# A change to a kernel

A Trainium2 kernel in Tile. Each change is traced through the code before it is run; then its result is given, and at the end why.

## The inputs

From the reference program:

~~~python
D_MODEL = 1024
BATCH = 1
SEQ = 256
DEPTH = 1
ATTN_HEADS = 8
HEAD_DIM = 64
ATTN_W = ATTN_HEADS * HEAD_DIM
MOBA_BLOCK = 256
MOBA_TOPK = 3
Q_CHUNK = 64
POOL_GROUPS = 4
POOL_GROUP_W = 128
POOL_W = POOL_GROUPS * POOL_GROUP_W
POOL_WINDOWS = (2, 4, 8, 16)
NUM_BUCKETS = 32
MAX_DISTANCE = 128
D_FF = 2816
CONV_W = 3
EPS = 1e-6
IN_W = 3 * ATTN_W + POOL_W + 2 * D_MODEL
DEPTH_2 = 2
D_MIX = D_MODEL
SB_WIDTH = D_MIX // 2
CONV_WIDTH = D_MIX - SB_WIDTH
SB_HEAD_DIM = 64
SB_HEADS = SB_WIDTH // SB_HEAD_DIM
CONV_K = 3
Q_BLOCK = 128
D_FF_2 = 7 * D_MODEL // 2
N_EXPERTS = 8
TOP_K = 2
D_PLE = 256
N_DENSE = (DEPTH_2 + 1) // 2
N_MOE = DEPTH_2 // 2
D_IN_PROJ = 3 * SB_WIDTH + 3 * CONV_WIDTH
_drawn_inputs = setup_inputs
def setup_inputs(seed=0):
    out = dict(first_inputs(seed))
    for name, value in second_inputs(seed + 1).items():
        if name != "x":
            out[name + "_2"] = value
    return out
def setup_inputs(seed=0):
    import zlib
    import numpy as np
    out = dict(_drawn_inputs(seed))
    spreads = {}
    factors = {'norm1_g': 8.0,
     'q_norm_g': 8.0,
     'k_norm_g': 8.0,
     'rel_bias': 6.17,
     'pool_scale': 6.363,
     'w_branch_attn': 3.144,
     'norm2_g': 4.312,
     'conv_b': 8.0,
     'q_norm_g_2': 4.929,
     'k_norm_g_2': 7.608,
     'conv_b_2': 2.678,
     'conv_out_g_2': 3.207,
     'ple_norm_g_2': 47.318,
     'attn_out_g_2': 4.669,
     'ffn_norm_g_2': 3.96}
    for name, (base, spread) in spreads.items():
        noise = np.random.default_rng([zlib.crc32(name.encode()), seed]).standard_normal(out[name].shape)
        drawn = base * np.exp(spread * noise) if base else spread * noise
        out[name] = __import__('jax').numpy.asarray(drawn.astype(out[name].dtype))
    for name, factor in factors.items():
        out[name] = (out[name] * factor).astype(out[name].dtype)
    return out
~~~

## The kernel

This version passes the check below. Parts that the changes do not touch are left out, as marked.

~~~python
import math
from contextlib import ExitStack, contextmanager
import numpy as np
import concourse.bass as bass
import concourse.tile as tile
from concourse import mybir
from concourse._compat import with_exitstack
F32 = mybir.dt.float32
F32R = mybir.dt.float32r
BF = mybir.dt.bfloat16
I32 = mybir.dt.int32
AF = mybir.ActivationFunctionType
OP = mybir.AluOpType
AX = mybir.AxisListType
PSUM = bass.MemoryType.PSUM
S = 256
D = 1024
H = 8
HD = 64
EPS = 1e-6
NEG = -1e30
BIG = 3e38
DFF1 = 2816
DFF2 = 3584
NE = 8
BUCKETS = 32
WINDOWS = (2, 4, 8, 16)
def _bucket(dist):
    n = np.maximum(dist, 0)
    exact = BUCKETS // 2
    nf = np.maximum(n, 1).astype(np.float32)
    large = exact + (np.log(nf / np.float32(exact)) / np.float32(math.log(128 / exact))
                     * np.float32(BUCKETS - exact)).astype(np.int32)
    return np.where(n < exact, n, np.minimum(large, BUCKETS - 1))
# ... lines 35 to 58 left out
def _onehot():
    dist = 255 - np.arange(384)
    oh = (np.arange(BUCKETS)[:, None] == _bucket(dist)[None, :]).astype(np.float32)
    mask = np.where(dist < 0, NEG, 0.0).astype(np.float32)[None, :]
    return np.ascontiguousarray(np.concatenate([oh, mask], axis=0))
_VECS = ["c", "ada_b", "norm1_g", "norm2_g", "q_norm_g", "k_norm_g", "pool_scale", "conv_w", "conv_b",
         "mix_norm_g_2", "q_norm_g_2", "k_norm_g_2", "conv_w_2", "conv_b_2", "attn_out_g_2",
         "conv_out_g_2", "ffn_norm_g_2", "ple_norm_g_2"]
def _vec_rows(name, a):
    if name.startswith(("q_norm", "k_norm")):
        a = np.concatenate([a, a], axis=-1)
    return a.reshape(-1, 128)
class Slices:
    def __init__(self, t, parts):
        self.parts, at = {}, 0
        for tag, size, bufs in parts:
            self.parts[tag] = [t[:, at + i * size:at + (i + 1) * size] for i in range(bufs)]
            at += size * bufs
    def tile(self, shape, dtype, name, tag, bufs=1):
        t = self.parts[tag].pop(0)
        self.parts[tag].append(t)
        return t if len(shape) == 2 else t.rearrange("p (a b) -> p a b", a=shape[1])
@with_exitstack
def kernel_body(ctx: ExitStack, tc: tile.TileContext, d, vat, cat, out, upto=99):
    nc = tc.nc
    act, dve, pe = nc.scalar, nc.vector, nc.tensor
    cp = ctx.enter_context(tc.tile_pool(name="cp", bufs=1))
    wp = ctx.enter_context(tc.tile_pool(name="wp", bufs=1))
    xp = ctx.enter_context(tc.tile_pool(name="xp", bufs=1))
    sp = ctx.enter_context(tc.tile_pool(name="sp", bufs=2))
    psum = {}
    @contextmanager
    def stage(name, bufs=1, **banks):
        with tc.tile_pool(name=name, bufs=bufs, reuse_waits="tile") as p, \
                tc.tile_pool(name="p" + name, bufs=1, space=PSUM, reuse_waits="tile") as q:
            psum.update(pool=q, bufs=banks)
            yield p
    def bank(tag, name="pt"):
        return psum["pool"].tile([128, 2, 256], F32, name=name, tag=tag, bufs=psum["bufs"][tag])
    def flat(t):
        return t.rearrange("p a b -> p (a b)")
    def rows(w):
        return w.rearrange("(k p) n -> p k n", p=128)
    raws = [wp, wp, wp]
    turn = [0]
    def load(src, pieces=1, columns=1, also=None):
        _, a, b = src.shape
        pool = raws[turn[0] % len(raws)]
        turn[0] += 1
        t = pool.tile([128, 4096], F32, name="raw", tag="raw", bufs=sum(p is pool for p in raws))
        v = t[:, :a * b].rearrange("p (a b) -> p a b", a=a)
        for i in range(0, a, a // pieces):
            for j in range(0, b, b // columns):
                ks, cs = slice(i, i + a // pieces), slice(j, j + b // columns)
                nc.sync.dma_start(v[:, ks, cs], src[:, ks, cs])
        if also is not None:
            _, c, e = also.shape
            w = t[:, a * b:a * b + c * e].rearrange("p (a b) -> p a b", a=c)
            nc.sync.dma_start(w, also)
            return v, w
        return v
    fillers = []
    def split(v, bufs=5, direct=False, eng=dve):
        if fillers:
            fillers.pop(0)()
        _, a, b = v.shape
        if direct:
            w = wp.tile([128, 1024], F32, name="wraw", tag="wlo", bufs=bufs)
            w = w[:, :a * b].rearrange("p (a b) -> p a b", a=a)
            nc.sync.dma_start(w, v)
            v = w
        hi = wp.tile([128, 1024], F32R, name="whi", tag="whi", bufs=bufs)
        lo = wp.tile([128, 1024], F32R, name="wlo", tag="wlo", bufs=bufs)
        hv = hi[:, :a * b].rearrange("p (a b) -> p a b", a=a)
        lv = lo[:, :a * b].rearrange("p (a b) -> p a b", a=a)
        act.activation(hv, v, AF.Copy)
        eng.tensor_sub(lv, v, hv.bitcast(F32))
        return hv, lv
# ... lines 137 to 139 left out
    def no_table():
        table.update(name=None, load=None, uses=[])
# ... lines 142 to 154 left out
    def mm(o, a, b, start, stop):
        pe.matmul(o, a, b, start=start, stop=stop, skip_group_check=True)
    def mm3(o, ah, al, bh, bl, start, stop):
        mm(o, ah, bh, start, False)
        mm(o, ah, bl, False, False)
        mm(o, al, bh, False, stop)
    def pair(shape, tag, pool=None, bufs=1):
        pool = pool or xp
        return (pool.tile(shape, F32R, name=tag + "h", tag=tag + "h", bufs=bufs),
                pool.tile(shape, F32R, name=tag + "l", tag=tag + "l", bufs=bufs))
    def to_pair(hi, lo, src):
        act.activation(hi, src, AF.Copy)
        dve.tensor_sub(lo, src, hi.bitcast(F32))
    def col(name, i):
        o = vat[name] + i
        return vec[:, o:o + 1]
    def cst(name):
        o, n = cat[name]
        return ct[:, o:o + n]
    def bc2(t):
        return t[:, None, :].to_broadcast([128, 2, 256])
    norms = [None, 512]
    def inv_sqrt(src, n, w, add=None):
        pool, width = norms
        y = pool.tile([128, width], F32, name="ry", tag="ry", bufs=2)[:, :w]
        q = pool.tile([128, width], F32, name="rq", tag="rq", bufs=2)[:, :w]
# ... lines 181 to 186 left out
        fn(y, y, AF.Exp, scale=-0.5)
# ... lines 188 to 194 left out
    def squares(eng=dve, n=4, apart=False):
        st = []
        def add(src):
            add.n += 1
            if not st or apart and add.n == n:
                tag = "sqt" if st else "sqa"
                st.append(sp.tile([128, 2, 256], F32, name=tag, tag=tag, bufs=1 + len(st)))
                act.activation(st[-1], src, AF.Square)
                return
            sq = sp.tile([128, 2, 256], F32, name="sqt", tag="sqt")
            act.activation(sq, src, AF.Square)
            eng.tensor_add(st[0], st[0], sq)
        add.parts, add.n = st, 0
        return add
    def rstd(sq, n, both=False):
        o = bank("mm")[:, 0]
        if len(sq.parts) == 1:
            acc = sq.parts[0]
            dve.tensor_add(acc[:, 0], acc[:, 0], acc[:, 1])
            pe.matmul(o, cst("ones"), acc[:, 0], start=True, stop=True)
        else:
            for i in range(4):
                mm(o, cst("ones"), sq.parts[i // 2][:, i % 2], i == 0, i == 3)
        r = inv_sqrt(o, n, 256)
        return (r, o) if both else r
    def feed(gain, apart=False):
        sq = squares(nc.gpsimd, apart=apart)
        x = pair([128, 8, 256], "x")
        def f(j):
            for k in (2 * j, 2 * j + 1):
                g = col(*gain(k))
                act.activation(x[0][:, k], h[:, k], AF.Copy, scale=g)
                dve.scalar_tensor_tensor(x[1][:, k], h[:, k], g, x[0][:, k].bitcast(F32),
                                         op0=OP.mult, op1=OP.subtract)
            sq(h[:, 2 * j:2 * j + 2])
        f.x, f.sq = x, sq
        return f
    def presplit(r, n, eng=dve):
        return r, [split(r[:, 2 * i:2 * i + 2], eng=eng) for i in range(n)]
    def gemm_rows(r, x, mid=None):
        r, units = r
        ps = [bank("mm") for _ in range(2)]
        for u in range(4):
            wh, wl = units[u] if u < len(units) else split(r[:, 2 * u:2 * u + 2])
            for k in (2 * u, 2 * u + 1):
                for c in range(4):
                    cs = slice(c * 128, (c + 1) * 128)
                    mm3(ps[c // 2][:, c % 2], wh[:, k % 2, cs], wl[:, k % 2, cs], x[0][:, k], x[1][:, k],
                        start=(c % 2 == 0 and k == 0), stop=(k == 7))
        if mid:
            mid()
        return ps
    def gemm(r, x, ev, before_last=None, mid=None, tag="mm", two=2):
        _, nk, n = r.shape
        step = min(n // 128, 8 // nk)
        p = None
        for c in range(n // 128):
            if c % step == 0:
                wh, wl = split(r[:, :, c * 128:(c + step) * 128])
                if before_last and c + step == n // 128:
                    before_last()
            if c % two == 0:
                p = bank(tag)
            cs = slice(c % step * 128, (c % step + 1) * 128)
            for k in range(nk):
                mm3(p[:, c % two], wh[:, k, cs], wl[:, k, cs], x[0][:, k], x[1][:, k],
                    start=(c % two == 0 and k == 0), stop=(k == nk - 1))
            if c % two == two - 1:
                if c < two and mid:
                    mid()
                ev(c // two, p)
    def gemm_v(r, x, ev):
        for hf in range(2):
            p = bank("mm")
            for kh in range(2):
                wh, wl = split(r[:, 4 * kh:4 * kh + 4, hf * 256:(hf + 1) * 256])
                for t in range(2):
                    ts = slice(t * 128, (t + 1) * 128)
                    for kk in range(4):
                        k = 4 * kh + kk
                        mm(p[:, t], x[0][:, k, ts], wh[:, kk], t == 0 and k == 0, False)
                        mm(p[:, t], x[0][:, k, ts], wl[:, kk], False, False)
                        mm(p[:, t], x[1][:, k, ts], wh[:, kk], False, k == 7)
            ev(hf, p)
    def block(w, b, width=512):
        return load(w[:, :, b * width:(b + 1) * width])
    ct = cp.tile([128, d["cst"].shape[1]], F32, name="ct")
    vec = cp.tile([128, d["vecs"].shape[1]], F32, name="vec")
    h = cp.tile([128, 8, 256], F32, name="h")
    nc.sync.dma_start(vec, d["vecs"])
    nc.sync.dma_start(h, d["xT"])
    nc.sync.dma_start(ct, d["cst"])
    ident = cst("ident")
    sc = cp.tile([128, 8], F32, name="sc")
    c8 = vec[:, vat["c"]:vat["c"] + 8]
    fn(sc, c8, AF.Exp, scale=-1.0)
    dve.tensor_scalar(sc, sc, 1.0, None, op0=OP.add)
    dve.reciprocal(sc, sc)
    dve.tensor_mul(sc, sc, c8)
    mod = cp.tile([128, 48], F32, name="mod")
    gm = cp.tile([128, 8], F32, name="gm")
    eps = cp.tile([128, 1], F32, name="eps")
    dve.memset(eps, EPS)
    qg = cp.tile([128, 3], F32, name="qg")
    dve.tensor_scalar(qg[:, 0:1], col("q_norm_g", 0), HD ** -0.5, None, op0=OP.mult)
    dve.tensor_scalar(qg[:, 1:3], vec[:, vat["q_norm_g_2"]:vat["q_norm_g_2"] + 2], HD ** -0.5, None,
                      op0=OP.mult)
    ada_w = rows(d["ada_w"][0])
    def modulation(part, pool, tag="acc", size=1024):
        st = {}
        def step(k):
            if k == 0:
                st["acc"] = pool.tile([128, size], F32, name="acc", tag=tag, bufs=1)[:, :1024]
            if k % 4 == 0:
                st["r"] = load(ada_w[:, k:k + 4, part * 1024:(part + 1) * 1024], pieces=2)
            acc, c = st["acc"], sc[:, k:k + 1]
            if k == 0:
                dve.tensor_scalar(acc, st["r"][:, 0], c, None, op0=OP.mult)
            else:
                dve.scalar_tensor_tensor(acc, st["r"][:, k % 4], c, acc, op0=OP.mult, op1=OP.add)
        def last():
            p = bank("mm")
            for j in range(8):
                mm(p[:, 0, j:j + 1], st["acc"][:, j * 128:(j + 1) * 128], cst("ones")[:, 0:1], j == 0, True)
            o = part * 8
            dve.tensor_add(mod[:, o:o + 8], p[:, 0, :8], vec[:, vat["ada_b"] + o:vat["ada_b"] + o + 8])
        return [lambda k=k: step(k) for k in range(8)], last
    def modulate_along(parts, pool, every=1):
        for part in parts:
            steps, last = modulation(part, pool)
            for f in steps + [lambda: None] * 2 + [last]:
                fillers.extend([f] + [lambda: None] * (every - 1))
    def m_col(i, k):
        return mod[:, i * 8 + k:i * 8 + k + 1]
    def gains(norm, i, k=0, n=8):
        v, o = vat[norm] + k, (i + 1) * 8 + k
        dve.scalar_tensor_tensor(gm[:, k:k + n], mod[:, o:o + n], 1.0, vec[:, v:v + n], op0=OP.add, op1=OP.mult)
    def add_gated(i):
        def f(j, p):
            for n in range(2):
                k = 2 * j + n
                dve.scalar_tensor_tensor(h[:, k], p[:, n], m_col(i, k), h[:, k],
                                         op0=OP.mult, op1=OP.add)
        return f
    def add_h(j, p):
        dve.tensor_add(h[:, 2 * j:2 * j + 2], h[:, 2 * j:2 * j + 2], p)
    def head_norm(dst, gain, add):
        def f(j, p):
            sq = norms[0].tile([128, 512], F32, name="hsq", tag="rq", bufs=2)
            act.activation(sq, flat(p), AF.Square)
            pn = bank("acc")
            pe.matmul(flat(pn), cst("blk"), sq, start=True, stop=True)
            r = inv_sqrt(flat(pn), HD, 512, add=add)
            dve.scalar_tensor_tensor(dst[:, 2 * j:2 * j + 2], p, gain,
                                     r.rearrange("p (a b) -> p a b", a=2), op0=OP.mult, op1=OP.mult)
        return f
    def weighted_v(po, rs, hd, vt, wt):
        vs = slice(hd * 64, hd * 64 + 64)
        n = hd // 2 % 2
        mm(po[rs, n], vt[:, 0, vs], wt[:, :256], n == 0, False)
        mm(po[rs, n, 128:], vt[:, 1, vs], wt[:, 256:], False, True)
    def ffn(w1, w3, w2, dff, x, gate_up, finish, fp, first, before_last):
# ... lines 357 to 359 left out
        def down(i, g, r2):
            last = i == nh - 1
            ws = [split(r2[:, kk:kk + 1]) for kk in range(2)]
            if last:
                before_last()
            for n in range(8):
                for kk in range(2):
                    c = slice(n * 128, (n + 1) * 128)
                    wh, wl = ws[kk]
                    mm3(accs[n // 2][:, n % 2], wh[:, 0, c], wl[:, 0, c], g[0][:, kk], g[1][:, kk],
                        start=(i == 0 and n % 2 == 0 and kk == 0), stop=(last and kk == 1))
                if last and n % 2:
                    finish(n // 2, accs[n // 2])
        i = 0
        for o in range(0, dff, 512):
            w = min(512, dff - o)
            r1 = None if i == 0 else load(w1[:, :, o:o + w])
            r3 = load(w3[:, :, o:o + w])
            ups = gemm_rows(first, x) if i == 0 else []
            for hf in range(w // 256):
                cs = slice(hf * 256, (hf + 1) * 256)
                g = pair([128, 2, 256], "g", fp, bufs=4)
                banks = [ups.pop(0)] if ups else []
                if not banks:
                    gemm(r1[:, :, cs], x, lambda j, p: banks.append(p))
                gemm(r3[:, :, cs], x, lambda j, p: banks.append(p))
                gate_up(i, banks[0], banks[1], g)
                if hf == 0:
                    r2 = load(w2[:, o // 128:(o + w) // 128])
                todo.append((i, g, r2[:, 2 * hf:2 * hf + 2]))
                i += 1
                if len(todo) > 2:
                    down(*todo.pop(0))
        while todo:
            down(*todo.pop(0))
    with stage("b1", po=1, acc=3, mm=4) as bp:
        norms[:] = bp, 512
        sq = squares()
        for j in range(4):
            sq(h[:, 2 * j:2 * j + 2])
        r1 = bp.tile([128, 256], F32, name="r1", tag="wsum", bufs=2)
        dve.tensor_copy(r1, rstd(sq, D))
        w_in = rows(d["w_in"][0])
        x = pair([128, 8, 256], "x")
        xn = bp.tile([128, 8, 256], F32, name="xn", tag="ga")
        qn = bp.tile([128, 4, 256], F32, name="qn")
        kn = bp.tile([128, 4, 256], F32, name="kn")
        vt = bp.tile([128, 2, 512], F32, name="vt")
        sums = bp.tile([128, 4, 512], F32, name="sums", tag="gp")
        def half_modulation(part, hf):
            at = part * 1024 + hf * 512
            r = load(ada_w[:, :, at:at + 512], pieces=4)
            acc = [sums[:, 2 * (1 - part) + i] for i in range(2)]
            for k in range(8):
                a = acc[k % 2]
                if k < 2:
                    dve.tensor_scalar(a, r[:, k], sc[:, k:k + 1], None, op0=OP.mult)
                else:
                    dve.scalar_tensor_tensor(a, r[:, k], sc[:, k:k + 1], a, op0=OP.mult, op1=OP.add)
            p = flat(bank("acc"))
            for i in range(2):
                for j in range(4):
                    mm(p[:, j:j + 1], acc[i][:, j * 128:j * 128 + 128], cst("ones")[:, 0:1],
                       i == 0 and j == 0, i == 1)
            o = part * 8 + hf * 4
            dve.tensor_add(mod[:, o:o + 4], p[:, :4], vec[:, vat["ada_b"] + o:vat["ada_b"] + o + 4])
        ps = [[bank("mm") for _ in range(2)] for _ in range(2)]
        for hf in range(2):
            half_modulation(1, hf)
            gains("norm1_g", 0, 4 * hf, 4)
            half_modulation(0, hf)
            for k in range(4 * hf, 4 * hf + 4):
                dve.scalar_tensor_tensor(xn[:, k], h[:, k], gm[:, k:k + 1], r1, op0=OP.mult, op1=OP.mult)
                act.activation(x[0][:, k], xn[:, k], AF.Identity, bias=m_col(0, k))
                dve.scalar_tensor_tensor(x[1][:, k], xn[:, k], m_col(0, k), x[0][:, k].bitcast(F32),
                                         op0=OP.add, op1=OP.subtract)
            r = load(w_in[:, 4 * hf:4 * hf + 4, :1024], pieces=2)
            for u in range(2):
                for b in range(2):
                    wh, wl = split(r[:, 2 * u:2 * u + 2, b * 512:(b + 1) * 512], eng=(nc.gpsimd, dve)[hf])
                    for kk in range(2):
                        k = 4 * hf + 2 * u + kk
                        for c in range(4):
                            cs = slice(c * 128, (c + 1) * 128)
                            mm3(ps[b][c // 2][:, c % 2], wh[:, kk, cs], wl[:, kk, cs], x[0][:, k], x[1][:, k],
                                start=(c % 2 == 0 and k == 0), stop=(k == 7))
        rb = bp.tile([BUCKETS + 1, H], F32, name="rb")
        oh = bp.tile([BUCKETS + 1, 384], F32, name="ohb", tag="wt", bufs=2)
        dve.memset(rb[BUCKETS:BUCKETS + 1], 1.0)
        nc.gpsimd.dma_start(rb[:BUCKETS], d["rel_bias"])
        nc.gpsimd.dma_start(oh, d["onehot"])
        nxt = {}
        for j in range(2):
            head_norm(qn, qg[:, 0:1], None)(j, ps[0][j])
        for j in range(2):
            head_norm(kn, col("k_norm_g", 0), None)(j, ps[1][j])
        skew = nc.dram_tensor("skew", [H, 384], F32, kind="Internal").ap()
        pb = flat(bank("acc"))
        pe.matmul(pb[:H, :384], rb, oh, start=True, stop=True)
        brow = bp.tile([H, 384], F32, name="brow", tag="lg", bufs=2)
        act.activation(brow, pb[:H, :384], AF.Copy)
        nc.gpsimd.dma_start(skew, brow)
        bias = bp.tile([128, H, 256], F32, name="bias")
        nc.gpsimd.dma_start(bias, bass.AP(tensor=skew.tensor, offset=skew.offset,
                                          ap=[[1, 128], [384, H], [1, 256]]))
        modulate_along((2, 3, 4), bp)
        gemm_v(block(w_in, 2), x,
               lambda hf, p: act.activation(vt[:, :, hf * 256:(hf + 1) * 256], p, AF.Copy))
        for i in range(4):
            pf = bank("acc")
            pe.matmul(pf, cst("flip"), bias[:, 2 * i:2 * i + 2], start=True, stop=True)
            act.activation(bias[:, 2 * i:2 * i + 2], pf, AF.Copy)
        at = pair([128, 4, 256], "at", bp)
        parts = ((0, slice(0, 128), slice(128, 256)), (1, slice(128, 384), slice(0, 256)))
        for c in range(4):
            if c % 2 == 0:
                po = bank("po")
            for e in range(2):
                hd = 2 * c + e
                rs = slice(64 * e, 64 * e + 64)
                pl = flat(bank("acc"))
                mm(pl[:, :128], qn[rs, c, :128], kn[rs, c, :128], True, True)
                mm(pl[:, 128:384], qn[rs, c, 128:], kn[rs, c, :], False, True)
                lg = bp.tile([128, 384], F32, name="lg", tag="lg", bufs=2)
                nm = sp.tile([128, 2], F32, name="nm", tag="nm")
                sm = sp.tile([128, 2], F32, name="sm", tag="sm")
                for i, cs, bs in parts:
                    dve.tensor_add(lg[:, cs], pl[:, cs], bias[:, hd, bs])
                    dve.tensor_reduce(nm[:, i:i + 1], lg[:, cs], axis=AX.X, op=OP.max, negate=True)
                    fn(lg[:, cs], lg[:, cs], AF.Exp, bias=nm[:, i:i + 1],
                                   accum_out=sm[:, i:i + 1])
                dve.reciprocal(sm, sm)
                for i, cs, bs in parts:
                    act.activation(lg[:, cs], lg[:, cs], AF.Copy, scale=sm[:, i:i + 1])
                pp = flat(bank("acc"))
                for i in range(3):
                    pe.transpose(pp[:, i * 128:(i + 1) * 128], lg[:, i * 128:(i + 1) * 128], ident)
                wt = bp.tile([128, 384], F32, name="wt", tag="wt", bufs=2)
                act.activation(wt, pp[:, :384], AF.Copy)
                weighted_v(po, rs, hd, vt, wt)
            to_pair(at[0][:, c], at[1][:, c], po[:, c % 2])
        pq = pair([128, 4, 256], "pq", bp)
        pin = bp.tile([128, 4, 256], F32, name="pin")
        gemm(block(w_in, 3), x,
             lambda j, p: act.activation(pin[:, 2 * j:2 * j + 2], p, AF.Copy))
        plh, pll = split(load(d["pool_w"][0].rearrange("g c d -> c g d")))
        for g, win in enumerate(WINDOWS):
            src = pin[:, g]
            cur, step = src, 1
            while step < win:
                nx = bp.tile([128, 256], F32, name="wsum", tag="wsum", bufs=2)
                nc.gpsimd.tensor_add(nx[:, step:], cur[:, step:], cur[:, :256 - step])
                nc.gpsimd.tensor_copy(nx[:, :step], cur[:, :step])
                cur, step = nx, 2 * step
            df = bp.tile([128, 256], F32, name="pdf", tag="lg", bufs=2)
            pd = pair([128, 256], "pd", bp)
            e = win - 1
            nc.gpsimd.tensor_mul(df[:, :e], cur[:, :e], cst("icnt")[:, :e])
            nc.gpsimd.tensor_sub(df[:, :e], df[:, :e], src[:, :e])
            dve.scalar_tensor_tensor(df[:, e:], cur[:, e:], 1.0 / win, src[:, e:],
                                     op0=OP.mult, op1=OP.subtract)
            to_pair(pd[0], pd[1], df)
            pg = bank("acc")
            mm3(pg[:, 0], plh[:, g], pll[:, g], pd[0], pd[1], True, True)
            act.activation(df, pg[:, 0], AF.Copy, scale=col("pool_scale", g))
            to_pair(pq[0][:, g], pq[1][:, g], df)
        ga = bp.tile([128, 8, 256], F32, name="ga", tag="ga")
        gp = bp.tile([128, 8, 256], F32, name="gp", tag="gp")
        for b in range(4):
            g, o = (ga, 4 * b) if b < 2 else (gp, 4 * (b - 2))
            gemm(block(w_in, 4 + b), x, lambda j, p, g=g, o=o: act.activation(
                g[:, o + 2 * j:o + 2 * j + 2], p, AF.Copy))
        mg = pair([128, 8, 256], "x")
        ra = load(rows(d["w_branch_attn"][0]))
        rp = load(rows(d["w_branch_pool"][0]))
        for q in range(4):
            cs = slice(q * 256, (q + 1) * 256)
            ks = slice(2 * q, 2 * q + 2)
            banks = []
            gemm(ra[:, :, cs], at, lambda j, p: banks.append(p))
            gemm(rp[:, :, cs], pq, lambda j, p: banks.append(p))
            fn(ga[:, ks], ga[:, ks], AF.Sigmoid)
            fn(gp[:, ks], gp[:, ks], AF.Sigmoid)
            dve.tensor_mul(ga[:, ks], ga[:, ks], banks[0])
            dve.tensor_mul(gp[:, ks], gp[:, ks], banks[1])
            dve.tensor_add(ga[:, ks], ga[:, ks], gp[:, ks])
            to_pair(mg[0][:, ks], mg[1][:, ks], ga[:, ks])
        w_out = rows(d["w_out"][0])
        w_up = rows(d["w_up"][0])
        sq = squares(apart=True)
        hg = bp.tile([128, 8, 256], F32, name="hg", tag="ga")
        gains("norm2_g", 3)
        def add_out(j, p):
            add_gated(2)(j, p)
            sq(h[:, 2 * j:2 * j + 2])
            for k in (2 * j, 2 * j + 1):
                act.activation(hg[:, k], h[:, k], AF.Copy, scale=gm[:, k:k + 1])
        def first_up():
            nxt["w"] = presplit(block(w_up, 0), 2)
# ... lines 559 to 561 left out
        x = pair([128, 8, 256], "x")
        with tc.manual_schedule(engines={dve.engine}):
            for k in range(10):
                if k < 8:
                    dve.tensor_mul(hg[:, k], hg[:, k], r)
                    act.activation(x[0][:, k], hg[:, k], AF.Identity, bias=m_col(3, k))
                if k > 1:
                    dve.scalar_tensor_tensor(x[1][:, k - 2], hg[:, k - 2], m_col(3, k - 2),
# ... lines 570 to 573 left out
    def add_raws(pool, n):
        i = turn[0] % len(raws)
        raws[:] = [pool] * n + raws[i:] + raws[:i]
        turn[0] = 0
    def drop_raws(pool):
        i = turn[0] % len(raws)
        raws[:] = [p for p in raws[i:] + raws[:i] if p is not pool]
        turn[0] = 0
    with stage("f1", 2, acc=4, mm=4) as fp:
        norms[:] = fp, 256
        add_raws(fp, 2)
        fillers.extend([lambda: None] * 10)
        modulate_along((5,), fp, 2)
        def conv3(y, p, i):
            w = lambda t: col("conv_w", t * 44 + i)
            act.activation(y, p, AF.Identity, scale=w(2), bias=col("conv_b", i))
            dve.scalar_tensor_tensor(y[:, 1:], p[:, :255], w(1), y[:, 1:], op0=OP.mult, op1=OP.add)
            dve.scalar_tensor_tensor(y[:, 2:], p[:, :254], w(0), y[:, 2:], op0=OP.mult, op1=OP.add)
        def gate_up1(i, p1, p3, g):
            yg = fp.tile([128, 2, 256], F32, name="yg")
            yv = fp.tile([128, 2, 256], F32, name="yv")
            for n in range(2):
                conv3(yg[:, n], p1[:, n], 2 * i + n)
                conv3(yv[:, n], p3[:, n], 22 + 2 * i + n)
            fn(yg, yg, AF.Silu)
            dve.tensor_mul(yg, yg, yv)
            to_pair(g[0], g[1], yg)
        def finish1(j, p):
            if j == 0:
                nxt["f"] = feed(lambda k: ("mix_norm_g_2", k))
            add_gated(5)(j, p)
            nxt["f"](j)
        def first_in():
            drop_raws(fp)
            nxt["w"] = presplit(block(rows(d["w_in_2"][0]), 0), 3)
# ... lines 609 to 613 left out
    add_raws(ctx.enter_context(tc.tile_pool(name="w2", bufs=1, reuse_waits="tile")), 2)
    rw = cp.tile([128, 8, NE], F32, name="rw")
    nc.gpsimd.dma_start(rw, rows(d["router_w_2"][0]))
    rwp = cp.tile([128, 8, 2 * NE], F32R, name="rwp")
    nc.gpsimd.tensor_copy(rwp[:, :, :NE], rw)
    nc.gpsimd.tensor_sub(rwp[:, :, NE:], rw, rwp[:, :, :NE].bitcast(F32))
    before = cp.tile([128, 128], BF, name="before")
    ones = cp.tile([128, 128], BF, name="ones")
    dve.tensor_copy(before, cst("before"))
    dve.tensor_copy(ones, cst("ones"))
    def mixer(l, after):
        with stage(f"m{l}", po=1, acc=3, mm=4) as bp:
# ... lines 626 to 628 left out
            rr = bp.tile([128, 256], F32, name="rr")
            epsv = bp.tile([128, 256], F32, name="epsv")
            def norm_in():
                r, m = rstd(nxt["f"].sq, D, True)
                dve.tensor_copy(rr, r)
                dve.tensor_scalar(epsv, m, D * EPS, HD * EPS / D, op0=OP.add, op1=OP.mult)
            qk = bp.tile([128, 8, 256], F32, name="qk", tag="mxh")
            qn, kn = qk[:, :4], qk[:, 4:]
            vt = bp.tile([128, 2, 512], F32, name="vt", tag="vt")
# ... lines 638 to 641 left out
            rt = bp.tile([128, 2], F32, name="rt")
            for t in range(2):
                pe.transpose(pr[:, t, :128], rr[:, t * 128:(t + 1) * 128], ident)
            dve.tensor_copy(rt, pr[:, :, 0])
            def ev_v(hf, p):
                for t in range(2):
                    act.activation(vt[:, t, hf * 256:(hf + 1) * 256], p[:, t], AF.Copy,
                                   scale=rt[:, t:t + 1])
            gemm_v(block(w2in, 2), x, ev_v)
            at = bp.tile([128, 4, 256], F32, name="atn")
            asq, ysq = squares(), squares()
            for c in range(4):
                if c % 2 == 0:
                    po = bank("po")
                for e in range(2):
# ... lines 657 to 661 left out
                    e1 = bp.tile([128, 384], F32, name="e1", tag="e1", bufs=2)
# ... lines 663 to 665 left out
                    s = bp.tile([128, 384], F32, name="spl", tag="spl", bufs=2)
                    dve.scalar_tensor_tensor(s, z, 0.0, e1, op0=OP.max, op1=OP.add)
                    sd = s.rearrange("p (a b) -> p a b", a=3)[:, 0:3:2]
                    dve.tensor_mul(sd, sd, cst("before")[:, None, :].to_broadcast([128, 2, 128]))
# ... lines 670 to 672 left out
                    wt = bp.tile([128, 384], F32, name="wt", tag="wt", bufs=2)
# ... lines 674 to 681 left out
            u = bp.tile([128, 8, 256], F32, name="u", tag="mxl")[:, :4]
            y = bp.tile([128, 4, 256], F32, name="y")
# ... lines 684 to 700 left out
            def half_norm(src, sq, gain, k0):
                r = rstd(sq, 512)
                for k in range(4):
                    dve.scalar_tensor_tensor(src[:, k], src[:, k], col(gain, l * 4 + k), r,
                                             op0=OP.mult, op1=OP.mult)
                    to_pair(mx[0][:, k0 + k], mx[1][:, k0 + k], src[:, k])
            w_o = rows(d["w_o_2"][l])
            pre = {}
            def ev_b(j, p):
                ks = slice(2 * j, 2 * j + 2)
                dve.tensor_mul(y[:, ks], y[:, ks], p)
                ysq(y[:, ks])
            def first_o():
                pre["r"] = load(w_o[:, 0:4])
                pre["u"] = [split(pre["r"][:, k:k + 1]) for k in range(3)]
# ... lines 716 to 732 left out
    def first_dense():
        nxt["w"] = presplit(load(rows(d["dense_w1_2"][0])[:, :, :512]), 2)
        nxt["f"] = feed(lambda k: ("ffn_norm_g_2", k))
        return nxt["f"]
    def dense_ffn(l):
        with stage("f2", 2, acc=4, mm=4) as fp:
# ... lines 739 to 741 left out
            rr = fp.tile([128, 256], F32, name="rr", bufs=1)
            def gate_up2(i, p1, p3, g):
                if i == 0:
                    r = rstd(sq, D)
                    dve.tensor_copy(rr, r)
                y1 = fp.tile([128, 2, 256], F32, name="y1")
                y3 = fp.tile([128, 2, 256], F32, name="y3")
                dve.tensor_mul(y1, p1, bc2(rr))
                dve.tensor_mul(y3, p3, bc2(rr))
                fn(y1, y1, AF.Silu)
                dve.tensor_mul(y1, y1, y3)
                to_pair(g[0], g[1], y1)
            def finish2(j, p):
                if j == 0:
                    nxt["f"] = feed(lambda k: ("ple_norm_g_2", k))
                add_h(j, p)
                nxt["f"](j)
            def first_gate():
                nxt["e"] = gate_blocks(l), projection_load(l)
            ffn(rows(d["dense_w1_2"][0]), rows(d["dense_w3_2"][0]), rows(d["dense_w2_2"][0]), DFF2, x,
                gate_up2, finish2, fp, nxt["w"], first_gate)
    def gate_blocks(l, n=3):
        wg = rows(d["ple_gate_w_2"][l])
        wg = [block(wg, b) for b in range(2)]
        return [presplit(wg[0], n) if n else wg[0], wg[1]]
    def projection_load(l):
        return load(rows(d["ple_proj_w_2"][l]), also=d["pT"][:, l])
    def projection(wj, pt, tag, ev):
        pp = split(pt)
        return lambda j: gemm(wj[:, :, j * 256:(j + 1) * 256], pp, lambda _, p: ev(j, p), tag=tag)
    def embedding(l, ep, projected=None):
# ... lines 773 to 775 left out
        rr = ep.tile([128, 256], F32, name="rr", tag="rr", bufs=1)
        def norm_in():
            r = rstd(sq, D)
            dve.tensor_copy(rr, r)
# ... lines 780 to 783 left out
        def ev_g(j, p, n=2):
# ... lines 785 to 789 left out
            t = ep.tile([128, 2, 256], F32, name="gt", tag="gt", bufs=2)[:, :n]
# ... lines 791 to 798 left out
        def first_in():
            nxt["w"] = presplit(block(rows(d["w_in_2"][1]), 0), 2)
# ... lines 801 to 806 left out
    def expert_blocks(e):
        w1, w3, w2 = (rows(d[n][0][e]) for n in ("moe_w1_2", "moe_w3_2", "moe_w2_2"))
        for j in range(8):
            if j < 7:
                yield w1[:, :, j * 512:(j + 1) * 512]
                yield w3[:, :, j * 512:(j + 1) * 512]
            if j > 0:
                yield w2[:, 4 * j - 4:4 * j]
    def one_hot(mp, place, e):
        oh = mp.tile([128, 2, 2, 128], F32R, name="oneh", tag="oneh")
        for n in range(2):
            for t in range(2):
                dve.tensor_scalar(oh[:, t, n], cst("iota"), place[:, t, e + n:e + n + 1], None,
                                  op0=OP.is_equal)
        return oh
    def experts(mp, fh, fl, place, comb, base, es, first=(), hot=None, along={}, finish=None, ahead=None):
        direct = base > 0
        first = list(first)
        def weights(src):
            return first.pop(0) if first else src if direct else load(src)
        pl = place
        if base:
            pl = mp.tile([128, 2, NE], F32, name="place2", tag="place2")
            dve.tensor_scalar(pl, place, -float(base), None, op0=OP.add)
        w1, w3, w2 = (d[n][0] for n in ("moe_w1_2", "moe_w3_2", "moe_w2_2"))
        def gather(e, oh):
            xg = pair([128, 8, 256], "x")
            for k in range(8):
                p = bank("mm" if e == es[0] and k % 3 else "acc")
                for i, src in enumerate((fh, fl)):
                    for t in range(2):
                        mm(p[:, 0], src[:, t, k * 128:(k + 1) * 128], oh[:, t], i == 0 and t == 0, i == 1 and t == 1)
                gain = col("ffn_norm_g_2", 8 + k)
                act.activation(xg[0][:, k], p[:, 0], AF.Copy, scale=gain)
                dve.scalar_tensor_tensor(xg[1][:, k], p[:, 0], gain, xg[0][:, k].bitcast(F32),
                                         op0=OP.mult, op1=OP.subtract)
            return xg
        def slots(e, oh):
            p = flat(bank("acc"))
            for t in range(2):
                pe.transpose(p[:, t * 128:(t + 1) * 128], oh[:, t, e % 2].bitcast(F32), ident)
            g = mp.tile([128, 256], F32R, name="sl", tag="sl", bufs=3)
            dve.tensor_copy(g, p[:, :256])
            for t in range(2):
                mm(p[:, 256:257 + NE], oh[:, t, e % 2].bitcast(F32), comb[:, t], t == 0, t == 1)
            gc = mp.tile([128, 1 + NE], F32, name="gc", tag="gc", bufs=3)
            dve.tensor_copy(gc, p[:, 256:257 + NE])
            return g, gc[:, NE:], gc[:, e:e + 1]
# ... lines 855 to 871 left out
        def down(e, j, g, st):
# ... lines 873 to 888 left out
            def scaled():
                yh = wp.tile([128, 1024], F32R, name="yh", tag="whi", bufs=5)
                yl = wp.tile([128, 1024], F32R, name="yl", tag="wlo", bufs=5)
                for n in range(2):
                    c = slice(n * 512, (n + 1) * 512)
                    act.activation(yh[:, c], st["y"][n], AF.Copy, scale=gc)
                    dve.scalar_tensor_tensor(yl[:, c], st["y"][n], gc, yh[:, c].bitcast(F32),
                                             op0=OP.mult, op1=OP.subtract)
                parts[:] = yh, yl
            def combine():
                yh, yl = parts
                for q in range(4):
                    p = bank("acc")
                    for i in range(2):
                        c = slice((2 * q + i) * 128, (2 * q + i + 1) * 128)
                        mm(p[:, i], yh[:, c], sl, i == 0, False)
                        mm(p[:, i], yl[:, c], sl, False, True)
                    if finish and e == es[-1]:
                        finish(q, p)
                    else:
                        add_h(q, p)
# ... lines 910 to 917 left out
        for e in es:
# ... lines 919 to 926 left out
            for j in range(7):
                cs = slice(j * 512, (j + 1) * 512)
                norm = st["slots"][1]
                if ahead and (e, j) == (0, 0):
                    a1 = ahead(oh)
                    a = mp.tile([128, 512], F32, name="ga", tag="ga", bufs=2)
                    act.activation(a, a1, AF.Copy)
                else:
                    p1 = up(weights(rows(w1[e])[:, :, cs]), xg, e % 2 * 128)
                    p3 = up(weights(rows(w3[e])[:, :, cs]), xg, e % 2 * 128)
                    a = mp.tile([128, 512], F32, name="ga", tag="ga", bufs=2)
# ... lines 938 to 951 left out
    def moe(l, first):
        with stage("mo", y=2, mm=4, acc=2) as mp:
# ... lines 954 to 959 left out
            def dense(q):
                wh, wl = units[q]
                for t in range(2):
                    ts = slice(t * 128, (t + 1) * 128)
                    for kk in range(2):
                        k = 2 * q + kk
                        mm(p1[t], x[0][:, k, ts], wh[:, kk], k == 0, False)
                        mm(p1[t], x[0][:, k, ts], wl[:, kk], False, False)
                        mm(p1[t], x[1][:, k, ts], wh[:, kk], False, k == 7)
# ... lines 969 to 973 left out
            lt = mp.tile([2 * NE, 512], F32, name="lt", tag="ga", bufs=2)[:, :256]
# ... lines 975 to 990 left out
            top = mp.tile([128, 2, 2], F32, name="top")
            eq = mp.tile([128, 2, 2, NE], F32, name="eq")
            ix = mp.tile([128, 2, 2], F32, name="ix")
            ohs = mp.tile([128, 2, 2, NE], F32, name="ohs")
            left = mp.tile([128, 2, NE], F32, name="left")
# ... lines 996 to 1007 left out
            sel = mp.tile([128, 2, NE], BF, name="sel")
# ... lines 1009 to 1015 left out
            place = mp.tile([128, 2, NE], F32, name="place")
# ... lines 1017 to 1027 left out
            fh = mp.tile([128, 2, 1024], F32R, name="fh", tag="fh")
            fl = mp.tile([128, 2, 1024], F32R, name="fl", tag="fl")
# ... lines 1030 to 1032 left out
            comb = mp.tile([128, 2, NE + 1], F32, name="comb")
            rt = comb[:, :, NE]
            mosti = mp.tile([1, 1], I32, name="mosti")
            def gates():
                dve.tensor_copy(rt, inv_sqrt(pr[:, 0:2], D, 2))
                gt = mp.tile([128, 3, 2], F32, name="gates")
# ... lines 1039 to 1049 left out
                most = mp.tile([1, 1], F32, name="most")
# ... lines 1051 to 1053 left out
            def first_silu(oh):
                p = flat(bank("mm"))
                for t in range(2):
                    a = mp.tile([128, 512], F32, name="ga", tag="ga", bufs=2)
                    fn(a, p1[t], AF.Silu, scale=rt[:, t:t + 1])
                    mm(p, oh[:, t, 0].bitcast(F32), a, t == 0, t == 1)
                return p
# ... lines 1061 to 1070 left out
            def project():
                w = projection_load(l)
                done["p"] = mp.tile([128, 8, 256], F32, name="pj", tag="fh")
                f = projection(*w, "acc",
                               lambda j, p: act.activation(done["p"][:, 2 * j:2 * j + 2], p, AF.Copy))
                for j in range(4):
                    f(j)
            def first_gate():
                drop_raws(mp)
                w = gate_blocks(l, 0)
                def after():
                    nxt["e"] = [presplit(w[0], 1), w[1]], None
                return after
            def finish(j, p):
                if j == 0:
                    nxt["f"] = feed(lambda k: ("ple_norm_g_2", l * 8 + k))
                add_h(j, p)
                nxt["f"](j)
            experts(*a, 0, range(4, 8), ahead, None, {(6, 2): project, (7, 7): first_gate},
                    finish)
            if upto > 7:
                embedding(l, Slices(mp.tile([128, 2048], F32, name="scratch", tag="fl"),
                                    [("ry", 256, 1), ("rq", 256, 2), ("rr", 256, 1),
                                     ("gt", 512, 2)]), done["p"])
    def first_experts():
        w = [load(b) for b, _ in zip(expert_blocks(0), range(5))]
        nxt["w"] = [presplit(w[0], 4, nc.gpsimd)] + w[1:]
        nxt["f"] = feed(lambda k: ("ffn_norm_g_2", 8 + k), True)
        return nxt["f"]
# ... lines 1100 to 1120 left out
_RAW = ["ada_w", "w_in", "rel_bias", "pool_w", "w_branch_attn", "w_branch_pool", "w_out", "w_up", "w_down",
        "w_in_2", "w_o_2", "dense_w1_2", "dense_w3_2", "dense_w2_2", "router_w_2", "moe_w1_2", "moe_w3_2",
        "moe_w2_2", "ple_gate_w_2", "ple_proj_w_2"]
def _feature_rows(a):
    return np.ascontiguousarray(a.T.reshape(-1, 128, a.shape[0]).transpose(1, 0, 2))
def layout(inputs):
    arrays = {n: np.ascontiguousarray(inputs[n]) for n in _RAW}
    rows, vat, at = [], {}, 0
    for n in _VECS:
        r = _vec_rows(n, np.asarray(inputs[n]))
        vat[n] = at
# ... lines 1132 to 1140 left out
def kernel(**inputs):
# ... lines 1142 to 1144 left out
    data, vat, cat = layout(inputs)
    arrays, d = {}, {}
    for name, a in data.items():
        arrays[f"in_{name}_dram"] = a
        d[name] = nc.dram_tensor(f"in_{name}_dram", a.shape, mybir.dt.from_np(a.dtype),
                                 kind="ExternalInput").ap()
    out = nc.dram_tensor("out_0_dram", (128, 8, 256), F32, kind="ExternalOutput").ap()
# ... lines 1152 to 1157 left out
~~~

## The check

Each version is built for the chip and then run in the instruction-level simulator with its race detector on. The run must end, and the outputs must be finite and agree with the reference within bounds. A version can fail by a data race, a semaphore race, a deadlock, NaN or inf, wrong values, a read of memory that it has not written, or a refusal by the build. The simulator fills memory that was never written with NaN and refuses most reads of bytes that still belong to an earlier tile. Tile gives a tile its slot at its first write; tiles of one tag take their slots in the order in which the code first writes them, while other ready work may be reordered; a deadlock over slots is found when the kernel is built.

## Change 1, to the kernel above

~~~diff
--- before.py
+++ after.py
@@ -406,43 +406,83 @@
         kn = bp.tile([128, 4, 256], F32, name="kn")
         vt = bp.tile([128, 2, 512], F32, name="vt")
         sums = bp.tile([128, 4, 512], F32, name="sums", tag="gp")
+        ps = [[bank("mm") for _ in range(2)] for _ in range(2)]
         def half_modulation(part, hf):
             at = part * 1024 + hf * 512
+            o = part * 8 + hf * 4
             r = load(ada_w[:, :, at:at + 512], pieces=4)
-            acc = [sums[:, 2 * (1 - part) + i] for i in range(2)]
-            for k in range(8):
-                a = acc[k % 2]
-                if k < 2:
-                    dve.tensor_scalar(a, r[:, k], sc[:, k:k + 1], None, op0=OP.mult)
-                else:
-                    dve.scalar_tensor_tensor(a, r[:, k], sc[:, k:k + 1], a, op0=OP.mult, op1=OP.add)
-            p = flat(bank("acc"))
-            for i in range(2):
-                for j in range(4):
-                    mm(p[:, j:j + 1], acc[i][:, j * 128:j * 128 + 128], cst("ones")[:, 0:1],
-                       i == 0 and j == 0, i == 1)
-            o = part * 8 + hf * 4
-            dve.tensor_add(mod[:, o:o + 4], p[:, :4], vec[:, vat["ada_b"] + o:vat["ada_b"] + o + 4])
-        ps = [[bank("mm") for _ in range(2)] for _ in range(2)]
-        for hf in range(2):
-            half_modulation(1, hf)
+            st = {}
+            def steps(ks):
+                for k in ks:
+                    a, c = sums[:, 2 * (1 - part) + k % 2], sc[:, k:k + 1]
+                    if k < 2:
+                        dve.tensor_scalar(a, r[:, k], c, None, op0=OP.mult)
+                    else:
+                        dve.scalar_tensor_tensor(a, r[:, k], c, a, op0=OP.mult, op1=OP.add)
+            def total():
+                p = st["p"] = flat(bank("acc"))
+                for i in range(2):
+                    for j in range(4):
+                        mm(p[:, j:j + 1], sums[:, 2 * (1 - part) + i, j * 128:j * 128 + 128],
+                           cst("ones")[:, 0:1], i == 0 and j == 0, i == 1)
+            def put():
+                dve.tensor_add(mod[:, o:o + 4], st["p"][:, :4], vec[:, vat["ada_b"] + o:vat["ada_b"] + o + 4])
+            return steps, total, put
+        def scaled(hf):
             gains("norm1_g", 0, 4 * hf, 4)
-            half_modulation(0, hf)
             for k in range(4 * hf, 4 * hf + 4):
                 dve.scalar_tensor_tensor(xn[:, k], h[:, k], gm[:, k:k + 1], r1, op0=OP.mult, op1=OP.mult)
+        def shifted(hf):
+            for k in range(4 * hf, 4 * hf + 4):
                 act.activation(x[0][:, k], xn[:, k], AF.Identity, bias=m_col(0, k))
                 dve.scalar_tensor_tensor(x[1][:, k], xn[:, k], m_col(0, k), x[0][:, k].bitcast(F32),
                                          op0=OP.add, op1=OP.subtract)
-            r = load(w_in[:, 4 * hf:4 * hf + 4, :1024], pieces=2)
-            for u in range(2):
-                for b in range(2):
-                    wh, wl = split(r[:, 2 * u:2 * u + 2, b * 512:(b + 1) * 512], eng=(nc.gpsimd, dve)[hf])
-                    for kk in range(2):
-                        k = 4 * hf + 2 * u + kk
-                        for c in range(4):
-                            cs = slice(c * 128, (c + 1) * 128)
-                            mm3(ps[b][c // 2][:, c % 2], wh[:, kk, cs], wl[:, kk, cs], x[0][:, k], x[1][:, k],
-                                start=(c % 2 == 0 and k == 0), stop=(k == 7))
+        def unit(hf, i, eng):
+            u, b = i // 2, i % 2
+            return split(ws[hf][:, 2 * u:2 * u + 2, b * 512:(b + 1) * 512], eng=eng)
+        def products(hf, i, w):
+            u, b = i // 2, i % 2
+            for kk in range(2):
+                k = 4 * hf + 2 * u + kk
+                for c in range(4):
+                    cs = slice(c * 128, (c + 1) * 128)
+                    mm3(ps[b][c // 2][:, c % 2], w[0][:, kk, cs], w[1][:, kk, cs], x[0][:, k], x[1][:, k],
+                        start=(c % 2 == 0 and k == 0), stop=(k == 7))
+        scale, shift, ws = [], [], []
+        for hf in range(2):
+            scale.append(half_modulation(1, hf))
+            shift.append(half_modulation(0, hf))
+            ws.append(load(w_in[:, 4 * hf:4 * hf + 4, :1024], pieces=2))
+        with tc.manual_schedule(engines={dve.engine, pe.engine, act.engine}):
+            scale[0][0](range(8))
+            scale[0][1]()
+            shift[0][0](range(6))
+            scale[0][2]()
+            shift[0][0](range(6, 8))
+            shift[0][1]()
+            scaled(0)
+            us = [unit(0, i, nc.gpsimd) for i in range(2)]
+            shift[0][2]()
+            shifted(0)
+            us += [unit(0, i, nc.gpsimd) for i in range(2, 4)]
+            scale[1][0](range(4))
+            products(0, 0, us[0])
+            products(0, 1, us[1])
+            scale[1][0](range(4, 8))
+            scale[1][1]()
+            products(0, 2, us[2])
+            shift[1][0](range(4))
+            scale[1][2]()
+            scaled(1)
+            shift[1][0](range(4, 8))
+            products(0, 3, us[3])
+            shift[1][1]()
+            us = [unit(1, i, nc.gpsimd) for i in range(1)]
+            shift[1][2]()
+            shifted(1)
+            us += [unit(1, i, dve) for i in range(1, 4)]
+            for i in range(4):
+                products(1, i, us[i])
         rb = bp.tile([BUCKETS + 1, H], F32, name="rb")
         oh = bp.tile([BUCKETS + 1, 384], F32, name="ohb", tag="wt", bufs=2)
         dve.memset(rb[BUCKETS:BUCKETS + 1], 1.0)
@@ -462,9 +502,9 @@
         bias = bp.tile([128, H, 256], F32, name="bias")
         nc.gpsimd.dma_start(bias, bass.AP(tensor=skew.tensor, offset=skew.offset,
                                           ap=[[1, 128], [384, H], [1, 256]]))
-        modulate_along((2, 3, 4), bp)
         gemm_v(block(w_in, 2), x,
                lambda hf, p: act.activation(vt[:, :, hf * 256:(hf + 1) * 256], p, AF.Copy))
+        modulate_along((2, 3, 4), bp)
         for i in range(4):
             pf = bank("acc")
             pe.matmul(pf, cst("flip"), bias[:, 2 * i:2 * i + 2], start=True, stop=True)
~~~

### Trace

1. The diff, in order.
   - `ps` (four `mm` banks) is now named before `half_modulation`.
   - `half_modulation` still loads into a `raw` slot at the call, but returns `steps, total, put`, which touch `sums`, an `acc` bank and four columns of `mod`.
   - The new `scaled`, `shifted`, `unit` and `products` carry the old loop body (`gm`, `xn`, `x`, `whi`/`wlo`, `ps`).
   - Six loads are issued in a row, then a `manual_schedule` over DVE, PE and ACT orders the pieces.
   - `modulate_along((2, 3, 4), bp)` moves from before `gemm_v(block(w_in, 2), ...)` to after it, so the queue `fillers` is filled later.

2. Raw slots. Is there a cycle, with six loads and three slots? `raws = [wp, wp, wp]` gives `bufs=3`. The loads are L1 scale 0, L2 shift 0, L3 `ws[0]`, L4 scale 1, L5 shift 1, L6 `ws[1]`. L4 needs L1 released, whose last reader is `scale[0][0](range(8))`, the first DVE work in the block. L5 needs L2, released by `shift[0][0](range(6, 8))`. The first reader of L4 is `scale[1][0](range(4))`, after both. L6 needs L3, whose last reader is the fourth `unit(0, i, nc.gpsimd)`; that precedes `unit(1, 0)`, the first reader of L6. All waits point backwards in the written order, so no cycle follows.

3. Split slots. `whi` and `wlo` have 5 each. The four half-0 units take slots 0 to 3 and `unit(1,0)` takes slot 4. Units (1,1), (1,2), (1,3) need the slots of units (0,0), (0,1), (0,2), released by `products(0, 0..2)`, all written earlier, on PE in an order that reaches them first. The GpSimd `tensor_sub` has three SBUF operands and no PSUM operand, so it is legal there.

4. `acc` banks: three slots, four `total()` calls (scale 0, shift 0, scale 1, shift 1). The fourth needs the first bank back; its reader `scale[0][2]()` comes well before `shift[1][1]()`. Each `put` reads `st["p"]` of its own call, because `st` and `o` are local to that call. `start` is true only at i == 0, j == 0, which suits one group set per bank: that matmul clears the bits of the bank, j = 1..3 then find them clear and overwrite, and i = 1 adds.

5. `sums`. Is a half overwritten before its total was taken? Scale uses rows 0 and 1 (part 1 gives 2 * 0 + k % 2), shift rows 2 and 3. `scale[1][0](range(4))` writes rows 0 and 1 after `scale[0][1]()` in trace order, and `shift[1][0](range(4))` writes rows 2 and 3 after `shift[0][1]()`. Tile tracks those write-after-read pairs and makes the semaphores.

6. Values inside the block. `scaled(0)` reads `mod[:, 8:12]`, put by `scale[0][2]()` (o = 8). `shifted(0)` reads columns 0..3, put by `shift[0][2]()` (o = 0). For half 1, `scaled(1)` reads 12..15 after `scale[1][2]()`, and `shifted(1)` reads 4..7 after `shift[1][2]()`. `products(0, 0, ...)` has k = 0 and 1 with `start` at k == 0 and even c; `products(1, 3, ...)` ends with k = 7 and `stop`. For each b the order of k is 0,1 then 2,3 and onwards, so the sums match the old ones. The `mm` bank from `rstd` is read into `r1` before `ps` is first written.

7. `split` opens with `if fillers: fillers.pop(0)()`. Do the splits in the block pop anything? `fillers = []` at creation and no printed line fills it earlier; `modulate_along` is still later, so nothing is popped, as before.

8. The moved `modulate_along`. Each part adds `steps + [lambda: None] * 2 + [last]`, 8 + 2 + 1 = 11 entries with `every=1`. Three parts give 33 entries: part 2 is 1..11, part 3 is 12..22, part 4 is 23..33. Entry 33 is part 4's `last()`, the only writer of `mod[:, 32:40]` (`o = part * 8` = 32).

9. Who reads those columns first? After the branch loop stands `gains("norm2_g", 3)`, with `o = (i + 1) * 8 + k` = 32 and n = 8, so it reads `mod[:, 32:40]`. The question is whether 33 splits are traced before it. Splits after the new position of `modulate_along`:
   - the flip loop and attention: none printed;
   - `gemm(block(w_in, 3), ...)`: nk = 8, n = 512, step = min(4, 1) = 1, so 4;
   - `split(load(d["pool_w"]...))`: 1, running total 5;
   - four gate blocks `4 + b`: 4 each, 16, total 21;
   - branch gemms: 512 rows give nk = 4, 256 columns, step = min(2, 2) = 2, so 1 split per gemm; two per q over four q's, 8, total 29.

10. Is 29 consistent with the passing code? There `modulate_along` came before `gemm_v`, which has 2 halves times 2 `kh`, 4 splits. 29 + 4 = 33, exactly the queue length: the last branch split popped entry 33 just before `gains`. The old margin was zero, which supports the count.

11. After the change, 29 pops leave entries 30 to 33: part 4's step 7, two empty ones and `last()`. They can be popped only by splits traced after `gains("norm2_g", 3)`. Lines 559 to 561 are left out, but they stand after that call, so whatever they split comes too late. Could Tile move the write forward? No: dependencies follow the traced order, so the later `last()` becomes a write-after-read of `mod[:, 32:40]`, held behind `gains`.

12. Does anything else write columns 32..39 earlier? Parts 0 and 1 write 0..15, part 2 writes 16..23 and part 3 writes 24..31. There is no memset of `mod`, which is a single allocation in `cp`. So `gains` reads eight columns never written, and the simulator's NaN fill is there. The result in `gm` scales `hg` through `act.activation(hg[:, k], h[:, k], AF.Copy, scale=gm[:, k:k + 1])`, feeding the FFN.

13. Other moved readers: `m_col(2, k)` in `add_gated(2)` needs entry 11, and `m_col(3, k)` needs entry 22; both are popped among the 29. The `acc` tile of part 4 is merely written and read later. These are sound.

14. Weighing. The reordered block closes in steps 2 to 6 on what is printed. The moved queue does not: the read of `mod[:, 32:40]` precedes its only write on every schedule. The forecast is a failure by a read of never-written memory at `gains("norm2_g", 3)`.

Verdict before the run: it reads memory that it has not written, or goes out of bounds (chance of passing: 3 in 100).

### Result

The version read memory that it had not written, or went out of bounds.

~~~text
RuntimeError: Attempt to read data for sbuf tensor mod_79 (id: 10) accessed memory that's uninitialized
~~~

## Trying a fix

Step 11 found this: `mod_79` is `mod`, whose columns 32 to 39 `gains("norm2_g", 3)` reads before part 4's `last()` is traced. A repair must supply four more pops; queueing before `gemm_v` does so, and that moved line alone is the fault.

~~~diff
--- before.py
+++ after.py
@@ -503,7 +503,7 @@
         nc.gpsimd.dma_start(bias, bass.AP(tensor=skew.tensor, offset=skew.offset,
                                           ap=[[1, 128], [384, H], [1, 256]]))
+        modulate_along((2, 3, 4), bp)
         gemm_v(block(w_in, 2), x,
                lambda hf, p: act.activation(vt[:, :, hf * 256:(hf + 1) * 256], p, AF.Copy))
-        modulate_along((2, 3, 4), bp)
         for i in range(4):
             pf = bank("acc")
~~~

The four splits of `gemm_v` raise the pops from 29 to 33, so entry 33 writes `mod[:, 32:40]` before `gains` reads it. The manual schedule stays whole, and its splits still find `fillers` empty. The filler loads again meet the `raw` slots as in the passing kernel. The remaining risk is a hidden fault in the reordered block, whose slots and accumulation order the trace found closed. Chance of passing: 93 in 100.

The patched version passed the check.

The pass confirms that queueing before `gemm_v` cures the read. Nothing is silenced, and `last()` of part 4 now really precedes `gains`. The patch takes back one hunk, the later queueing, and so runs fillers within `gemm_v` again; the manual schedule stays, and the patched version was not run on a chip. The try's "must supply four more pops" is too strong: without the two empty entries per part the queue has 27 entries, which 29 pops would finish. Calling the entries left in `fillers` just before `gains("norm2_g", 3)` would be another place to mend. No run tested either.

## Why change 1 failed

The rule comes from the code: each `split` pops one queued entry, and dependencies follow the order in which accesses are traced, so a queued write must be popped before its reader is traced. Before the change, the splits inside `gemm_v` protected these columns, with no margin. A chip would be harmed too (not run): `gains` would use stale bytes of `mod`.

The trace in hindsight. The forecast was right. Steps 8 to 12 decided it, with step 10 checking the count against the earlier kernel. Step 6 is loose, not wrong, in a detail: "The `mm` bank from `rstd` is read into `r1`". The code copies `r`, the return of `inv_sqrt`, into `r1`; the bank `o` is an argument of `inv_sqrt`, whose body is partly left out. Nothing in the finding depends on it. In step 2, "All waits point backwards in the written order" is false: the loads L4 to L6 are written before the readers that free their slots. No cycle follows because the work up to those readers needs none of L4 to L6. The patched version passes with the whole manual-schedule block unchanged, so the doubts closed in steps 2 to 6 are settled for the check.

To carry over. When a call that queues work popped once per split is moved, or the splits after it change, count the entries up to the one that writes each value and the splits left before that value's first read.
